# A change to a kernel

A Trainium2 kernel in raw Bass. Each change is traced through the code before it is run; then its result is given, and at the end why.

## The inputs

From the reference program:

~~~python
D_MODEL = 2048
BATCH = 1
SEQ = 256
DEPTH = 1
DEC_BATCH = 8
DEC_SEQ = 4
PAST_LEN = 2048
PAGE_SIZE = 128
A_HEADS = 8
A_DK = 128
A_DV = 128
A_KEY_WIDTH = A_HEADS * A_DK
A_WIDTH = A_HEADS * A_DV
HGRN_CHUNK = 64
B_HEADS = 16
B_KV_HEADS = 4
B_GROUP = B_HEADS // B_KV_HEADS
B_HD = 64
B_WIDTH = B_HEADS * B_HD
B_KV_WIDTH = B_KV_HEADS * B_HD
WINDOW = 128
ATTN_SCALE = 1.0 / math.sqrt(B_HD)
NEG_LOGIT = -1e30
LB_FLOOR = 1e-20
N_BUCKETS = 32
MAX_DISTANCE = 128
MIX_WIDTH = A_WIDTH + B_WIDTH
SPLIT_POINTS = (A_KEY_WIDTH,
                2 * A_KEY_WIDTH,
                2 * A_KEY_WIDTH + A_WIDTH,
                2 * A_KEY_WIDTH + 2 * A_WIDTH,
                2 * A_KEY_WIDTH + 2 * A_WIDTH + B_WIDTH,
                2 * A_KEY_WIDTH + 2 * A_WIDTH + B_WIDTH + B_KV_WIDTH)
IN_WIDTH = 2 * A_KEY_WIDTH + 2 * A_WIDTH + B_WIDTH + 2 * B_KV_WIDTH
D_FF = ((8 * D_MODEL // 3 + 255) // 256) * 256
RMS_EPS = 1e-6
_drawn_inputs = setup_inputs
def setup_inputs(seed: int = 0) -> dict:
    key = jax.random.key(seed)
    ks = jax.random.split(key, 20)
    w = min(WINDOW, PAST_LEN)
    def nrm(k, shape, scale):
        return scale * jax.random.normal(k, shape, jnp.float32)
    return {
        'x_prompt': nrm(ks[0], (BATCH, SEQ, D_MODEL), 1.0),
        'x_sample': nrm(ks[1], (DEC_BATCH, DEC_SEQ, D_MODEL), 1.0),
        'cache_k': nrm(ks[2], (DEPTH, DEC_BATCH, w, B_KV_HEADS, B_HD), 1.0),
        'cache_v': nrm(ks[3], (DEPTH, DEC_BATCH, w, B_KV_HEADS, B_HD), 1.0),
        'state_hgrn': nrm(ks[4], (DEPTH, DEC_BATCH, A_HEADS, A_DK, A_DV), 0.5),
        'norm_mix': 1.0 + nrm(ks[5], (DEPTH, D_MODEL), 0.02),
        'w_in': nrm(ks[6], (DEPTH, D_MODEL, IN_WIDTH), D_MODEL ** -0.5),
        'lower_bounds': 1.0 + nrm(ks[7], (DEPTH, A_KEY_WIDTH), 0.1),
        'hgrn_norm': 1.0 + nrm(ks[8], (DEPTH, A_DV), 0.02),
        'q_norm': 1.0 + nrm(ks[9], (DEPTH, B_HD), 0.02),
        'k_norm': 1.0 + nrm(ks[10], (DEPTH, B_HD), 0.02),
        'attn_sinks': nrm(ks[11], (DEPTH, B_HEADS), 0.5),
        'rel_bias_table': nrm(ks[12], (N_BUCKETS, B_HEADS), 0.5),
        'w_out': nrm(ks[13], (DEPTH, MIX_WIDTH, D_MODEL), MIX_WIDTH ** -0.5),
        'norm_ffn': 1.0 + nrm(ks[14], (DEPTH, D_MODEL), 0.02),
        'w_gate': nrm(ks[15], (DEPTH, D_MODEL, D_FF), D_MODEL ** -0.5),
        'w_up': nrm(ks[16], (DEPTH, D_MODEL, D_FF), D_MODEL ** -0.5),
        'w_down': nrm(ks[17], (DEPTH, D_FF, D_MODEL), D_FF ** -0.5),
    }
def setup_inputs(seed=0):
    import zlib
    import numpy as np
    out = dict(_drawn_inputs(seed))
    spreads = {}
    factors = {'hgrn_norm': 6.212, 'q_norm': 26.227, 'attn_sinks': 82.73, 'norm_ffn': 4.018}
    for name, (base, spread) in spreads.items():
        noise = np.random.default_rng([zlib.crc32(name.encode()), seed]).standard_normal(out[name].shape)
        drawn = base * np.exp(spread * noise) if base else spread * noise
        out[name] = __import__('jax').numpy.asarray(drawn.astype(out[name].dtype))
    for name, factor in factors.items():
        out[name] = (out[name] * factor).astype(out[name].dtype)
    return out
~~~

## The kernel

This version passes the check below. Parts that the changes do not touch are left out, as marked.

~~~python
import math
from contextlib import ExitStack
import numpy as np
import concourse.bass as bass
from concourse import mybir
F32 = mybir.dt.float32
F32R = mybir.dt.float32r
U8 = mybir.dt.uint8
ALU = mybir.AluOpType
ACT = mybir.ActivationFunctionType
AX = mybir.AxisListType
P = 128
D = 2048
KD = D // P
TP = 256
NB, LB = 8, 4
TS = NB * LB
T = TP + TS
NTT = 3
AH = 8
BH, KVH, G, HD = 16, 4, 4, 64
WIN = 128
F = 5632
# ... lines 24 to 32 left out
S_F, S_Q, S_I, S_G, S_O, S_O2, S_FFN = 12, 20, 28, 36, 44, 52, 60
FC = 4
NCH = F // (FC * P)
GU, DN = 2 * FC, 4
N_SLABS = S_FFN + NCH * (GU + DN)
RAW, WH, WL = 3, 3, 2
# ... lines 39 to 44 stand in the diff
S_LV = 29
S_VT = 30
S_SM = 32
# ... lines 48 to 60 left out
    ident = np.eye(P, dtype=np.float32)
# ... lines 62 to 67 left out
    small = np.concatenate([ident, pair_win, whole_win, own], axis=1)
# ... lines 69 to 80 left out
    early = np.zeros((P, 384 + LB * P), np.float32)
# ... lines 82 to 84 left out
def layer_kernel(nc, x_prompt, x_sample, cache_k, cache_v, state_hgrn, norm_mix, w_in, lower_bounds, hgrn_norm,
# ... lines 86 to 95 left out
    with ExitStack() as ctx:
        def sb(name, shape, dt=F32):
            return ctx.enter_context(nc.sbuf_tensor(name, shape, dt))
        def sem(name):
            return ctx.enter_context(nc.semaphore(name))
# ... lines 101 to 103 left out
        act_h = sb("act_h", [P, KD, T], F32R)
        act_l = sb("act_l", [P, KD, T], F32R)
# ... lines 106 to 111 left out
        reg_a = sb("reg_a", [P, 3072])
        reg_t = sb("reg_t", [P, 2016])
        small = sb("small", [P, 264])
# ... lines 115 to 120 left out
        ones = sb("ones", [P, P])
        ident = small[:, 0:128]
# ... lines 123 to 125 left out
        xT = reg_x[:, :].rearrange("p (k t) -> p k t", k=KD)
        xtok = reg_qkf[:, 0:NTT * D].rearrange("p (j d) -> p j d", j=NTT)
# ... lines 128 to 130 left out
        tmp = reg_t[:, :].rearrange("p (n t) -> p n t", t=T)
# ... lines 132 to 138 left out
        v_cache = reg_x[:, 2048:4096].rearrange("p (b c) -> p b c", b=NB)
        k_tok = reg_x[:, 4096:4608].rearrange("p (j c) -> p j c", j=2)
# ... lines 141 to 147 stand in the diff
        s_new_t = reg_t[0:TS, 576:1600].rearrange("p (b m) -> p b m", b=NB)
        s_out = reg_x[:, 640:896].rearrange("p (m t) -> p m t", m=8)
        s_bias = reg_t[:, 1600:1732]
# ... lines 151 to 153 left out
        early = reg_a[:, 0:896]
        table = reg_a[0:33, 896:912]
        by_dist = reg_a[0:BH, 912:1296]
        sink_col = reg_a[0:BH, 1296:1297]
# ... lines 158 to 169 left out
        rstd2 = tmp[:, 6, :]
        acc = [ctx.enter_context(nc.psum_tensor(f"acc{i}", [P, 512], F32)) for i in range(4)]
# ... lines 172 to 177 stand in the diff
        low_done = sem("low_done")
# ... lines 179 to 184 left out
        sq_done = sem("sq_done")
# ... lines 186 to 203 left out
        lut_done = sem("lut_done")
        lut_copied = sem("lut_copied")
# ... lines 206 to 209 left out
        sc_biased = sem("sc_biased")
# ... lines 211 to 215 left out
        pt_copied = sem("pt_copied")
        pv_done = sem("pv_done")
        mixh_done = sem("mixh_done")
        mixl_done = sem("mixl_done")
        vc_in = sem("vc_in")
        kc_in = [sem("kc_in0"), sem("kc_in1")]
        kc_t = sem("kc_t")
        kc_copied = sem("kc_copied")
        kn_copied = sem("kn_copied")
        qr_zero = sem("qr_zero")
        sb_new = sem("sb_new")
        qr_done = sem("qr_done")
        ss_done = sem("ss_done")
# ... lines 229 to 251 left out
        at_zero = sem("at_zero")
# ... lines 253 to 258 left out
        s0_new = sem("s0_new")
# ... lines 260 to 268 left out
        h_ssq = sem("h_ssq")
# ... lines 270 to 275 left out
        x_added = sem("x_added")
        sq2_done = sem("sq2_done")
        ssq2_done = sem("ssq2_done")
# ... lines 279 to 281 left out
        rstd2_done = sem("rstd2_done")
# ... lines 283 to 288 left out
        down_added = sem("down_added")
        yt_done = sem("yt_done")
        yt_copied_a = sem("yt_copied_a")
        yt_copied_v = sem("yt_copied_v")
        y_out = sem("y_out")
# ... lines 294 to 308 left out
        def gu_slab(c):
            return S_FFN + 8 * c if isinstance(c, int) and c < 2 else S_FFN + 8 * c + 4 * (c - 1)
# ... lines 311 to 325 left out
        def _(sp):
# ... lines 327 to 344 left out
            def down(c, cs):
                for i in range(DN):
                    src = w_down[bass.ds(c * (FC * P), FC * P), 512 * i:512 * i + 512]\
# ... lines 348 to 357 stand in the diff
                pool.dma_start(gains[:, 1, :], norm_ffn.rearrange("o (k p) -> p (o k)", p=P)).then_inc(consts_in, 16)
                for half in range(2):
                    rows = slice(HD * half, HD * half + HD)
                    pool.dma_start(head_g[rows, 0:1], q_norm.rearrange("o d -> d o")).then_inc(consts_in, 16)
                    pool.dma_start(head_g[rows, 1:2], k_norm.rearrange("o d -> d o")).then_inc(consts_in, 16)
# ... lines 363 to 366 left out
                pool.dma_start(table[0:N_BUCKETS, :], rel_bias_table).then_inc(early_in, 16)
                pool.dma_start(sink_col, attn_sinks.rearrange("o h -> h o")).then_inc(early_in, 16)
            pool.wait_ge(ones_set, 1)
            nc.gpsimd.memset(table[32:33, :], NEG).then_inc(at_zero, 1)
# ... lines 371 to 377 stand in the diff
            for h in range(BH):
                pool.dma_start(bias_rows[h:h + 1], by_dist[h:h + 1, :].unsqueeze(1).broadcast_to([1, P, 384]))\
                    .then_inc(lut_out, 16)
            pool.wait_ge(lut_out, 16 * BH)
# ... lines 382 to 395 left out
            for n in range(2 * KVH):
# ... lines 397 to 407 left out
                if n == 1:
# ... lines 409 to 411 left out
                    for b in range(NB):
                        rows = slice(LB * b, LB * b + LB)
                        out_dma(pool, sample_k[0, b, WIN - LB:WIN].rearrange("s k d -> s (k d)"), k_tok[rows, 1, :])
                        out_dma(pool, sample_v[0, b, WIN - LB:WIN].rearrange("s k d -> s (k d)"), v_tok[rows, 2, :])
            pool.wait_ge(sc_biased, 2 * KVH)
# ... lines 417 to 427 stand in the diff
            def load_state(h):
                pool.dma_start(s0[:, h % 2], state_hgrn[0, :, h].rearrange("b k v -> k b v")).then_inc(s0_in[h % 2], 16)
            pool.wait_ge(mixl_done, 2 * KVH + 1)
# ... lines 431 to 453 left out
            for i in range(AH // 2):
                pool.wait_ge(ps_copied, i + 1)
# ... lines 456 to 461 stand in the diff
            seq = [0]
# ... lines 463 to 479 left out
            def root(n, rows):
                act.wait_ge(ms_done, n)
                nc.scalar.activation(rows, rows, ACT.Sqrt).then_inc(rt_done, 1)
# ... lines 483 to 540 left out
            def exps(n):
                j = n % 2
                cols = slice(0, 2 * WIN) if j else slice(WIN, 2 * WIN)
                act.wait_ge(sc_max, n + 1)
                nc.scalar.activation(st[:, n % 2, 2, :], st[:, n % 2, 2, :], ACT.Exp)
                for h in range(G):
                    sc = scores[:, n % 2, h, cols]
                    ins = nc.scalar.activation(sc, sc, ACT.Exp, bias=st[:, n % 2, 1, h:h + 1],
                                               accum_out=st[:, n % 2, 3, h:h + 1])
                ins.then_inc(sc_exp, 1)
            def probs_copy(n):
# ... lines 552 to 558 left out
                ins.then_inc(pt_copied, 1)
            def out_high(n):
# ... lines 561 to 567 stand in the diff
# ... lines 568 to 625 left out
            def h_squares(heads):
# ... lines 627 to 629 left out
                for h in heads:
                    if h >= 2:
                        act.wait_ge(h_ssq, h - 1)
                    nc.scalar.activation(sig[:, h % 2, :], q_a[:, h, :], ACT.Square).then_inc(h_sq, 1)
            def h_high(heads):
# ... lines 635 to 651 stand in the diff
# ... lines 652 to 655 left out
# ... lines 656 to 665 stand in the diff
                    k_halves()
# ... lines 667 to 678 stand in the diff
# ... lines 679 to 694 left out
                if s == S_HN - 1:
# ... lines 696 to 708 stand in the diff
                    n = c * FC + t
                    if not up:
                        act.wait_ge(gate_scaled, n + 1)
                        nc.scalar.activation(tmp[:, 2 + t % 2, :], tmp[:, t % 2, :], ACT.Silu).then_inc(gate_silu, 1)
# ... lines 713 to 722 left out
# ... lines 723 to 741 stand in the diff
# ... lines 742 to 751 left out
            def mean_square(rows, ps, width, n):
                nc.vector.tensor_scalar(rows, ps, 1.0 / width, EPS, ALU.mult, ALU.add).then_inc(ms_done, 1)
                dve.wait_ge(rt_done, n)
            def norm1():
# ... lines 756 to 762 stand in the diff
# ... lines 763 to 775 left out
            def lower_bound():
# ... lines 777 to 781 left out
                link(nc.vector.tensor_tensor(e, e, r, ALU.mult))
# ... lines 783 to 796 stand in the diff
# ... lines 797 to 841 left out
            def softmax_back(n):
                dve.wait_ge(sc_exp, n + 1)
                link(nc.vector.tensor_tensor(st[:, n % 2, 3, :], st[:, n % 2, 3, :], st[:, n % 2, 2, :], ALU.add))
                nc.vector.reciprocal(st[:, n % 2, 4, :], st[:, n % 2, 3, :]).then_inc(sc_inv, 1)
            def out_low(n):
# ... lines 847 to 853 stand in the diff
                dve.wait_ge(qr_zero, 2)
# ... lines 855 to 869 stand in the diff
                if n == 0:
                    dve.wait_ge(sb_new, NB)
                    dve.wait_ge(pt_done, 2 * KVH)
                ps = mx[:, n, 0:3 * NK].rearrange("p (b s) -> p b s", b=3)[:, 0:nb, :]
                nc.vector.tensor_tensor(s_scores[:, b0:b0 + nb, 0:WIN], ps[:, :, 0:WIN],
                                        s_bias[:, 0:WIN].unsqueeze(1).broadcast_to([P, nb, WIN]), ALU.add)
                nc.vector.tensor_tensor(s_scores[:, b0:b0 + nb, WIN:NK], ps[:, :, WIN:NK],
                                        s_bias_new[:, b0:b0 + nb, :], ALU.add).then_inc(ss_biased, 1)
# ... lines 878 to 944 left out
            def new_states(h):
                dve.wait_ge(s0_in[h % 2], 16 * (h // 2 + 1))
                for half in range(2):
                    dve.wait_ge(sm_st, 2 * h + half + 1)
                    for b in range(4 * half, 4 * half + 4):
                        s = s0[:, h % 2, b, :]
                        ins = nc.vector.scalar_tensor_tensor(
                            out=s, in0=s, scalar=f_a[:, h, TP + LB * b:TP + LB * b + 1],
                            in1=mx[:, 2 + half, P * (b % 4):P * (b % 4) + P], op0=ALU.mult, op1=ALU.add)
                    ins.then_inc(s0_new, 1)
# ... lines 955 to 992 left out
            def gained_low(m):
                dve.wait_ge(xgh_done, m + 1)
                nc.vector.tensor_tensor(act_l[:, m, :], tmp[:, 2 + m % 4, :], act_h[:, m, :].bitcast(F32),
# ... lines 996 to 1033 stand in the diff
                    h_out(range(4 * (s - S_HN - 2), 4 * (s - S_HN - 1)))
# ... lines 1035 to 1040 left out
            for m in range(KD):
# ... lines 1042 to 1053 stand in the diff
                    t, up = divmod(i, 2)
# ... lines 1055 to 1076 left out
            def ahead(s, slot, units):
# ... lines 1078 to 1085 stand in the diff
                            dve.wait_ge(down_added, 16 * c - 15 + m)
                        dve.wait_ge(unit_done, units_ffn(c, i, True) - 3 + n)
                        nc.vector.tensor_tensor(xT[:, m, :], acc[n][:, 0:T], xT[:, m, :], ALU.add)\
# ... lines 1089 to 1100 stand in the diff
            def x_transpose(k):
                if k >= 4:
                    pe.wait_ge(sq_done, k - 3)
                for j in range(NTT):
                    rows = P if j < 2 else TS
# ... lines 1106 to 1108 left out
            def x_ssq(k):
                pe.wait_ge(sq_done, k + 1)
# ... lines 1111 to 1136 stand in the diff
                out = acc[bank][:, 0:T]
                for i in range(k):
                    ready(i)
                    mm(out, w_h[:, i, cols], a_hi[:, i, :], start=(i == 0), stop=False)
                    mm(out, w_h[:, i, cols], a_lo[:, i, :], start=False, stop=False)
                between()
                for i in range(k):
                    ins = mm(out, w_l[:, i, cols], a_hi[:, i, :], start=False, stop=(i == k - 1))
                ins.then_inc(unit_done, 1)
# ... lines 1146 to 1170 left out
            def prompt_scores(n):
                k, j = divmod(n, 2)
                width = 2 * WIN if j else WIN
# ... lines 1174 to 1184 stand in the diff
                    ins = mm(mx[:, par, 256 * gg:256 * gg + width], reg_g[half, 2 * k + gg, P * j:P * j + P],
                             k_both[half, k, 0:width], start=True, stop=True)
                ins.then_inc(sc_done, 1)
            def probs_transpose(n):
# ... lines 1189 to 1194 stand in the diff
                for blk in range(1 - j, 2):
                    for h in range(G):
                        ins = nc.tensor.transpose(mx[:, 2 + blk, P * h:P * h + P],
                                                  scores[:, n % 2, h, P * blk:P * blk + P], ident)
                ins.then_inc(pt_done, 1)
# ... lines 1200 to 1238 stand in the diff
                        ins = nc.tensor.transpose(mx[0:TS, 2 * n + 1, P * (b % 4):P * (b % 4) + P],
                                                  s_scores[:, b, WIN:NK], ident)
                    ins.then_inc(sp_t, 1)
            def sampled_out():
                pe.wait_ge(sp_copied, 2)
                pe.wait_ge(vc_in, 16)
                out = mx[0:HD, 0, :].rearrange("p (k b m) -> p k b m", k=KVH, b=NB)
                for k in range(KVH):
                    mm(out[:, k], v_tok[0:TS, 2, HD * k:HD * k + HD], s_new_t[:, :, 32 * k:32 * k + 16],
                       start=True, stop=True)
                    for b in range(NB):
                        ins = mm(out[:, k, b], v_cache[:, b, HD * k:HD * k + HD], s_probs_t[:, b, 32 * k:32 * k + 16],
                                 start=False, stop=True, skip_group_check=True)
                ins.then_inc(so_done, 1)
            def level(lv):
                pe.wait_ge(lv_next, lv) if lv else None
                if lv == 0:
                    pe.wait_ge(q_made, AH)
                    pe.wait_ge(k_made, AH)
# ... lines 1258 to 1263 stand in the diff
                        h, j = 2 * b + i // 2, i % 2
# ... lines 1265 to 1273 left out
            def mixer_banks_free(s):
                if s > S_VT:
                    pe.wait_ge(v_tokd, min(s - S_VT, AH))
                if s > S_SM:
# ... lines 1278 to 1284 stand in the diff
                for b in range(2):
# ... lines 1286 to 1290 left out
            def levels_kept(s):
                if s >= S_LV:
                    n = min(s - S_LV, 8)
                    pe.wait_ge(lv_kept, lv_units_through(n) if n < 8 else lv_units_through(7) + 2)
            def v_transpose(h):
                levels_kept(S_VT + h)
                pe.wait_ge(i_copied, h + 1)
                for j in range(NTT):
                    rows = P if j < 2 else TS
                    ins = nc.tensor.transpose(mx[0:rows, 0, P * j:P * j + P], iT[:, h % 2, P * j:P * j + rows], ident)
                ins.then_inc(v_t, 1)
            def sampled_head(h):
                levels_kept(S_SM + h)
# ... lines 1304 to 1310 stand in the diff
                mm(mx[:, 1, 0:TS], v_a[0:TS, 2, P * h:P * h + P], a_s[:, h, :], start=True, stop=True)
                for b in range(NB):
# ... lines 1313 to 1320 stand in the diff
                       start=True, stop=True).then_inc(sm_st, 1)
# ... lines 1322 to 1355 left out
            def h_broadcast(heads):
                pe.wait_ge(h_rowsd, 1)
                pe.wait_ge(ps_copied, AH // 2)
                for h in heads:
# ... lines 1360 to 1384 stand in the diff
                    cross()
# ... lines 1386 to 1388 left out
                if s in (S_HN, S_HN + 1):
# ... lines 1390 to 1403 stand in the diff
                    sampled_head(s - S_SM)
# ... lines 1405 to 1426 left out
            for s in range(S_FFN):
# ... lines 1428 to 1437 left out
                    def between():
                        in_the_middle(s)
                        low_parts(True)
                    passes(s % 4, s, KD, slice(0, P), act_h, act_l, ready, between)
                else:
# ... lines 1443 to 1447 left out
                    for n in range(2):
# ... lines 1449 to 1451 left out
                        passes(u % 4, s, 8, slice(P * n, P * n + P), a_hi, a_lo, lambda i: None,
# ... lines 1453 to 1460 stand in the diff
                    bank = bank_gu(cs, i)
# ... lines 1462 to 1468 left out
                    else:
                        pe.wait_ge(down_added, 16 * (c - 2) + 12 + i + 1)
                    s = gu_slab(c) + i
                    pe.wait_ge(high_done, s + 1)
# ... lines 1473 to 1480 stand in the diff
                for i in range(DN):
                    s = dn_slab(c) + i
                    pe.wait_ge(high_done, s + 1)
                    for n in range(4):
# ... lines 1485 to 1487 left out
                        elif isinstance(c, int) and c == NCH - 1:
                            pe.wait_ge(down_added, 16 * (c - 1) + 12 + n + 1)
                        else:
                            pe.wait_ge(inner_done if n % 2 else gate_scaled, (c + 1) * FC + 2 + n // 2 + 1)
# ... lines 1492 to 1511 stand in the diff
    return 4 * lv + min(lv, 3) + b
# ... lines 1513 to 1537 left out
~~~

## The check

Each version is built for the chip and then run in the instruction-level simulator with its race detector on. The run must end, and the outputs must be finite and agree with the reference within bounds. A version can fail by a data race, a semaphore race, a deadlock, NaN or inf, wrong values, a read of memory that it has not written, or a refusal by the build. The simulator fills memory that was never written with NaN and refuses most reads of bytes that still belong to an earlier tile.

## Change 1, to the kernel above

~~~diff
--- before.py
+++ after.py
@@ -39,6 +39,7 @@
 SLAB = 2048
 U_O = 44
 U_FFN = U_O + 32
+S_LUT = 4
 S_QKN = 12
 S_AT = 14
 S_SA = 24
@@ -141,7 +142,8 @@
         NK = WIN + TS
         s_scores = reg_a[:, 0:NB * NK].rearrange("p (b s) -> p b s", b=NB)
         s_bias_new = reg_a[:, 1280:1536].rearrange("p (b s) -> p b s", b=NB)
-        k_cache = reg_a[:, 1536:2048].rearrange("p (n c) -> p n c", n=2)
+        k_cache = [reg_a[:, 1536:2048].rearrange("p (n c) -> p n c", n=2),
+                   reg_t[:, 576:1088].rearrange("p (n c) -> p n c", n=2)]
         q_rows = reg_a[:, 2048:3072].rearrange("p (k b m) -> p k b m", k=KVH, b=NB)
         kT_cache = reg_x[:, 0:4 * NK].rearrange("p (n c s) -> p n c s", n=2, c=2)
         s_probs_t = reg_x[:, 1024:2048].rearrange("p (b m) -> p b m", b=NB)
@@ -172,6 +174,7 @@
         mx = ctx.enter_context(nc.psum_tensor("mx", [P, 4, 512], F32))
         x_in = sem("x_in")
         consts_in = sem("consts_in")
+        small_in = sem("small_in")
         early_in = sem("early_in")
         raw_in = [sem(f"raw_in{i}") for i in range(RAW)]
         high_done = sem("high_done")
@@ -348,10 +351,17 @@
                         .rearrange("(k p) n -> p k n", p=P)
                     load(dn_slab(c) + i, dn_slab(cs) + i, src, FC)
             ffn_walk(sp, gate_up, down)
+            for q in range(4):
+                cols = slice(512 * q, 512 * q + 512)
+                sp.wait_ge(yt_copied_a, 2 * q + 2)
+                sp.wait_ge(yt_copied_v, q + 1)
+                for j in range(2):
+                    sp.dma_start(y_prompt[0, P * j:P * j + P, cols], xtok[:, j, cols]).then_inc(y_out, 16)
+                sp.dma_start(y_sample.rearrange("b l d -> (b l) d")[:, cols], xtok[0:TS, 2, cols]).then_inc(y_out, 16)
+            sp.wait_ge(y_out, 16 * 12)
         @block.gpsimd
         def _(pool):
             nc.gpsimd.memset(ones[:], 1.0).then_inc(ones_set, 1)
-            pool.dma_start(small[:, :], c_small).then_inc(consts_in, 16)
             pool.dma_start(masks_f, c_masks).then_inc(early_in, 16)
             with nc.allow_non_contiguous_dma(reason="gains, a few KB"):
                 pool.dma_start(gains[:, 0, :], norm_mix.rearrange("o (k p) -> p (o k)", p=P)).then_inc(consts_in, 16)
@@ -371,7 +381,7 @@
             pool.wait_ge(at_zero, 1)
             pool.wait_ge(xt_copied, KD)
             pool.dma_start(x_spill, reg_x[:, :]).then_inc(spilled, 16)
-            pool.wait_ge(consts_in, 16 * 10)
+            pool.wait_ge(small_in, 16)
             nc.gpsimd.tensor_copy(head_rows.rearrange("p (c d) -> p c d", d=HD),
                                   ident[0:32, 0:20].unsqueeze(2).broadcast_to([32, 20, HD])).then_inc(rows_spread, 1)
             pool.wait_ge(lut_copied, 1)
@@ -417,11 +427,12 @@
             pool.wait_ge(pt_done, 2 * KVH)
             nc.gpsimd.memset(q_rows, 0.0).then_inc(qr_zero, 1)
             nc.gpsimd.memset(s_bias_new, NEG).then_inc(qr_zero, 1)
-            for b in range(NB):
-                if b >= 2:
-                    pool.wait_ge(kc_t, b - 1)
-                pool.dma_start(k_cache[:, b % 2, :], cache_k[0, b].rearrange("s k d -> s (k d)"))\
-                    .then_inc(kc_in[b % 2], 16)
+            for i in range(NB // 2):
+                if i >= 2:
+                    pool.wait_ge(kc_t, i - 1)
+                for n in range(2):
+                    pool.dma_start(k_cache[i % 2][:, n, :], cache_k[0, 2 * i + n].rearrange("s k d -> s (k d)"))\
+                        .then_inc(kc_in[i % 2], 16)
             pool.wait_ge(so_copied, 2)
             nc.gpsimd.memset(reg_a[:, :], 0.0).then_inc(at_zero, 1)
             nc.gpsimd.memset(a_s, 0.0).then_inc(at_zero, 1)
@@ -456,6 +467,16 @@
                 pool.dma_start(prompt_state[0, 0, 2 * i:2 * i + 2].rearrange("h k v -> k h v"), st_p)\
                     .then_inc(ps_out, 16)
             pool.wait_ge(ps_out, 16 * AH // 2)
+            pool.wait_ge(h_ssq, AH)
+            for m in range(KD):
+                pool.wait_ge(x_added, 17 + m)
+                if m >= 2:
+                    pool.wait_ge(sq2_done, 2 * m - 1)
+                nc.gpsimd.tensor_tensor(tmp[:, 1 if m else 0, :], xT[:, m, :], xT[:, m, :], ALU.mult)\
+                    .then_inc(sq2_done, 1)
+                if m:
+                    pool.wait_ge(sq2_done, 2 * m)
+                    nc.gpsimd.tensor_tensor(tmp[:, 0, :], tmp[:, 0, :], tmp[:, 1, :], ALU.add).then_inc(sq2_done, 1)
             pool.wait_ge(outs, 16 * n_outs[0])
         @block.scalar
         def _(act):
@@ -561,7 +582,7 @@
                 k, j = divmod(n, 2)
                 act.wait_ge(pv_done, n + 1)
                 nc.scalar.activation(mix_h[:, 2 * k:2 * k + 2, P * j:P * j + P],
-                                     mx[:, 0, 0:256].rearrange("p (m t) -> p m t", m=2), ACT.Copy).then_inc(mixh_done, 1)
+                                     mx[:, 2, 0:256].rearrange("p (m t) -> p m t", m=2), ACT.Copy).then_inc(mixh_done, 1)
             def q_to_rows():
                 act.wait_ge(qr_zero, 2)
                 for k in range(KVH):
@@ -635,17 +656,13 @@
                 for h in heads:
                     act.wait_ge(h_gated, h + 1)
                     nc.scalar.activation(act_h[:, h, :], q_a[:, h, :], ACT.Copy).then_inc(hh_done, 1)
-            def x2_tile(m):
-                act.wait_ge(x_added, 17 + m)
-                if m >= 2:
-                    act.wait_ge(ssq2_done, m - 1)
-                nc.scalar.activation(tmp[:, m % 2, :], xT[:, m, :], ACT.Square).then_inc(sq2_done, 1)
             def x2_high(m):
                 act.wait_ge(xg_done, m + 1)
                 act.wait_ge(unit_done, U_FFN)
                 nc.scalar.activation(act_h[:, m, :], tmp[:, 2 + m % 4, :], ACT.Copy).then_inc(xgh_done, 1)
             def raw_count(s, slot):
                 return (s - slot % RAW) * 16 // RAW + 16
+            act.dma_start(small[:, :], c_small).then_inc(small_in, 16)
             x_tiles()
             root(1, tmp[:, 6, :])
             high(0, 0, None)
@@ -656,10 +673,10 @@
             for s in range(S_FFN):
                 if 0 <= s - S_AT - 2 < 8:
                     out_high(s - S_AT - 2)
+                if 0 <= s - S_AT < 8:
+                    exps(s - S_AT)
                 if 0 <= s - S_AT - 1 < 8:
                     probs_copy(s - S_AT - 1)
-                if 0 <= s - S_AT < 8:
-                    exps(s - S_AT)
                 if s == S_QKN - 1:
                     root(2, norm_rows)
                 if s == S_QKN:
@@ -667,12 +684,12 @@
                     token_major()
                 if s == S_SA - 1:
                     q_to_rows()
-                if s == S_SA + 1:
+                if s == S_SA + 2:
                     s_exps()
-                if s == S_SA + 2:
+                if s == S_SA + 3:
                     s_probs_copy(0)
                     s_probs_copy(1)
-                if s == S_SA + 3:
+                if s == S_SA + 4:
                     s_out_copy()
                 if 0 <= s - S_PO < 4:
                     prompt_out_copy(2 * (s - S_PO))
@@ -696,13 +713,9 @@
                     h_squares(range(0, 2))
                 if s + WH < S_FFN + GU:
                     high(s + WH, s + WH, units_through(s))
-                if s >= S_O2:
-                    for m in (2 * (s - S_O2), 2 * (s - S_O2) + 1):
-                        x2_tile(m)
             for m in range(KD):
                 x2_high(m)
-                if m == 3:
-                    root(4, rstd2)
+            root(4, rstd2)
             def gate_up(c, cs):
                 for i in range(GU):
                     t, up = divmod(i, 2)
@@ -723,19 +736,15 @@
             def down(c, cs):
                 for i in range(DN):
                     ahead(dn_slab(c) + i, dn_slab(cs) + i, units_ffn(c, i, True))
+            def y_copies(q):
+                act.wait_ge(yt_done, q + 1)
+                for j in (0, 2):
+                    rows = P if j < 2 else TS
+                    nc.scalar.activation(xtok[0:rows, j, 512 * q:512 * q + 512], mx[0:rows, j, :], ACT.Copy)\
+                        .then_inc(yt_copied_a, 1)
             ffn_walk(act, gate_up, down)
-            for n in range(0, 12, 2):
-                j, q = divmod(n, 4)
-                rows = P if j < 2 else TS
-                act.wait_ge(yt_done, n + 1)
-                nc.scalar.activation(xtok[0:rows, j, 512 * q:512 * q + 512], mx[0:rows, n % 4, :], ACT.Copy)\
-                    .then_inc(yt_copied_a, 1)
-            act.wait_ge(yt_copied_a, 6)
-            act.wait_ge(yt_copied_v, 6)
-            act.dma_start(y_sample.rearrange("b l d -> (b l) d"), xtok[0:TS, 2, :]).then_inc(y_out, 16)
-            for j in range(2):
-                act.dma_start(y_prompt[0, P * j:P * j + P, :], xtok[:, j, :]).then_inc(y_out, 16)
-            act.wait_ge(y_out, 48)
+            for q in range(4):
+                y_copies(q)
         @block.vector
         def _(dve):
             seq = [0]
@@ -756,7 +765,7 @@
                 dve.wait_ge(ssq_done, KD)
                 mean_square(tmp[:, 6, :], acc[0][:, 0:T], D, 1)
                 link(nc.vector.reciprocal(tmp[:, 6, :], tmp[:, 6, :]))
-                dve.wait_ge(consts_in, 16 * 10)
+                dve.wait_ge(consts_in, 16 * 9)
                 def xn_low(k):
                     dve.wait_ge(acth_done, k + 1)
                     nc.vector.tensor_tensor(act_l[:, k, :], tmp[:, 2 + k % 4, :], act_h[:, k, :].bitcast(F32),
@@ -783,14 +792,14 @@
                 link(nc.vector.tensor_tensor(e, e, e, ALU.subtract))
                 link(nc.vector.tensor_scalar(x, e, LB_FLOOR, None, ALU.max))
                 link(nc.vector.tensor_scalar(d, e, -1.0, 1.0, ALU.mult, ALU.add))
-            def bias_tables():
+            def bias_by_distance():
                 dve.wait_ge(lut_done, 1)
                 nc.vector.tensor_copy(by_dist, mx[0:BH, 3, 0:384]).then_inc(lut_copied, 1)
+            def bias_of_rows():
                 dve.wait_ge(lut_done, 2)
-                nc.vector.tensor_copy(s_bias, mx[:, 3, 384:384 + 128 + LB] if False else mx[:, 2, 0:132])
+                nc.vector.tensor_copy(s_bias, mx[:, 2, 0:132])
                 nc.vector.tensor_copy(head_g[:, 3:4], mx[:, 2, 132:133]).then_inc(lut_copied, 1)
                 link(nc.vector.tensor_scalar(head_g[:, 0:1], head_g[:, 0:1], SCALE, None, ALU.mult))
-                dve.wait_ge(early_in, 64)
                 nc.vector.tensor_copy(masks[:, :], masks_f).then_inc(masks_done, 1)
             def evacuate(s):
                 ps = acc[s % 4][:, 0:T]
@@ -847,7 +856,7 @@
                 k, j = divmod(n, 2)
                 dve.wait_ge(mixh_done, n + 1)
                 nc.vector.tensor_tensor(mix_l[:, 2 * k:2 * k + 2, P * j:P * j + P],
-                                        mx[:, 0, 0:256].rearrange("p (m t) -> p m t", m=2),
+                                        mx[:, 2, 0:256].rearrange("p (m t) -> p m t", m=2),
                                         mix_h[:, 2 * k:2 * k + 2, P * j:P * j + P].bitcast(F32),
                                         ALU.subtract).then_inc(mixl_done, 1)
             def s_bias_place():
@@ -855,15 +864,14 @@
                 for b in range(NB):
                     nc.vector.tensor_copy(s_bias_new[:, b, LB * b:LB * b + LB], s_bias[:, WIN:WIN + LB])\
                         .then_inc(sb_new, 1)
-            def keys_copy(b):
-                dve.wait_ge(kc_t, b + 1)
-                if b == 0:
+            def keys_copy(i):
+                dve.wait_ge(kc_t, i + 1)
+                if i == 0:
                     dve.wait_ge(sc_biased, 2 * KVH)
-                if b >= 2:
-                    dve.wait_ge(ss_done, b - 1)
-                nc.vector.tensor_copy(kT_cache[:, b % 2, :, 0:WIN],
-                                      mx[:, 3, 256 * (b % 2):256 * (b % 2) + 256].rearrange("p (c s) -> p c s", c=2))\
-                    .then_inc(kc_copied, 1)
+                else:
+                    dve.wait_ge(ss_done, 2 * i)
+                nc.vector.tensor_copy(kT_cache[:, :, :, 0:WIN],
+                                      mx[:, 3, :].rearrange("p (n c s) -> p n c s", n=2, c=2)).then_inc(kc_copied, 1)
             def s_bias_add(n):
                 b0, nb = 3 * n, min(3, NB - 3 * n)
                 dve.wait_ge(ss_done, b0 + nb)
@@ -996,38 +1004,43 @@
                                         ALU.subtract).then_inc(xgl_done, 1)
             norm1()
             lower_bound()
-            bias_tables()
             low(1, 1, None)
             for s in range(S_FFN):
+                if 0 <= s - S_AT < 8:
+                    softmax_front(s - S_AT)
                 if 0 <= s - S_AT - 2 < 8:
                     out_low(s - S_AT - 2)
                 if 0 <= s - S_AT < 8:
-                    softmax_front(s - S_AT)
                     softmax_back(s - S_AT)
                 if s == S_QKN - 1:
                     qk_rows()
                 if s == S_QKN:
                     qk_norm()
+                if s == S_LUT:
+                    bias_by_distance()
+                if s == S_LUT + 1:
+                    bias_of_rows()
                 if s == S_SA - 1:
                     s_bias_place()
-                if s == S_SA:
-                    for b in range(NB):
-                        keys_copy(b)
-                        if b in (3, 6):
-                            s_bias_add(b // 3 - 1)
+                if S_SA <= s <= S_SA + 1:
+                    keys_copy(2 * (s - S_SA))
+                    keys_copy(2 * (s - S_SA) + 1)
+                if s == S_SA + 1:
+                    s_bias_add(0)
+                if s == S_SA + 2:
+                    s_bias_add(1)
                     s_bias_add(2)
-                if s == S_SA + 1:
                     s_softmax_front()
                     s_softmax_back()
-                if s == S_SA + 3:
+                if s == S_SA + 4:
                     s_out_low()
+                if 0 <= s - S_SM - 1 < AH:
+                    new_states(s - S_SM - 1)
                 if 0 <= s - S_LV < 8:
                     level_merge(s - S_LV)
                     next_level(s - S_LV)
                 if s == S_LV + 8:
                     cross_copy()
-                if 0 <= s - S_SM < AH:
-                    new_states(s - S_SM)
                 if s == S_HN + 1:
                     h_norm_rows()
                 if s in (S_HN + 2, S_HN + 3):
@@ -1042,12 +1055,11 @@
                 gained(m)
                 if m >= 2:
                     gained_low(m - 2)
-                if m == 3:
-                    dve.wait_ge(ssq2_done, KD)
-                    mean_square(rstd2, mx[:, 0, 0:T], D, 4)
-                    nc.vector.reciprocal(rstd2, rstd2).then_inc(rstd2_done, 1)
             gained_low(KD - 2)
             gained_low(KD - 1)
+            dve.wait_ge(ssq2_done, 1)
+            mean_square(rstd2, mx[:, 0, 0:T], D, 4)
+            nc.vector.reciprocal(rstd2, rstd2).then_inc(rstd2_done, 1)
             dve.wait_ge(rstd2_done, 1)
             def gate_up(c, cs):
                 for i in range(GU):
@@ -1078,8 +1090,13 @@
                 if isinstance(s, int) and s + WL >= N_SLABS:
                     return
                 low(s + WL, slot + WL, units)
+            def y_copy(q):
+                dve.wait_ge(yt_done, q + 1)
+                nc.vector.tensor_copy(xtok[:, 1, 512 * q:512 * q + 512], mx[:, 1, :]).then_inc(yt_copied_v, 1)
             def down(c, cs):
                 for i in range(DN):
+                    if i and isinstance(c, int) and c == NCH - 1:
+                        y_copy(i - 1)
                     for n in range(4):
                         m = 4 * i + n
                         if not (isinstance(c, int) and c == 0):
@@ -1089,12 +1106,7 @@
                             .then_inc(down_added, 1)
                     ahead(dn_slab(c) + i, dn_slab(cs) + i, units_ffn(c, i, True))
             ffn_walk(dve, gate_up, down)
-            for n in range(1, 12, 2):
-                j, q = divmod(n, 4)
-                rows = P if j < 2 else TS
-                dve.wait_ge(yt_done, n + 1)
-                nc.vector.tensor_copy(xtok[0:rows, j, 512 * q:512 * q + 512], mx[0:rows, n % 4, :])\
-                    .then_inc(yt_copied_v, 1)
+            y_copy(3)
         @block.tensor
         def _(pe):
             mm = nc.tensor.matmul
@@ -1111,26 +1123,26 @@
                 mm(acc[0][:, 0:T], ones[:, :], tmp[:, k % 2, :], start=(k == 0), stop=(k == KD - 1))\
                     .then_inc(ssq_done, 1)
             pe.wait_ge(x_in, 48)
-            pe.wait_ge(consts_in, 16 * 10)
+            pe.wait_ge(small_in, 16)
             pe.wait_ge(ones_set, 1)
             for k in range(KD + 2):
                 if k < KD:
                     x_transpose(k)
                 if k >= 2:
                     x_ssq(k - 2)
-            pe.wait_ge(early_in, 64)
-            pe.wait_ge(at_zero, 1)
-            pe.wait_ge(sq_done, KD)
-            mm(mx[0:BH, 3, 0:384], table[:, :], early[0:33, 0:384], start=True, stop=True).then_inc(lut_done, 1)
-            pe.wait_ge(lut_copied, 1)
-            for l in range(LB):
-                mm(mx[:, 2, 0:132], early[0:BH, 384 + P * l:384 + P * l + P], by_dist[:, 127 - l:127 - l + 132],
-                   start=(l == 0), stop=(l == LB - 1))
-            for l in range(LB):
-                ins = mm(mx[:, 2, 132:133], early[0:BH, 384 + P * l:384 + P * l + P], sink_col,
-                         start=(l == 0), stop=(l == LB - 1))
-            ins.then_inc(lut_done, 1)
-            pe.wait_ge(lut_copied, 2)
+            def bias_by_distance():
+                pe.wait_ge(early_in, 64)
+                pe.wait_ge(at_zero, 1)
+                mm(mx[0:BH, 3, 0:384], table[:, :], early[0:33, 0:384], start=True, stop=True).then_inc(lut_done, 1)
+            def bias_of_rows():
+                pe.wait_ge(lut_copied, 1)
+                for l in range(LB):
+                    mm(mx[:, 2, 0:132], early[0:BH, 384 + P * l:384 + P * l + P], by_dist[:, 127 - l:127 - l + 132],
+                       start=(l == 0), stop=(l == LB - 1))
+                for l in range(LB):
+                    ins = mm(mx[:, 2, 132:133], early[0:BH, 384 + P * l:384 + P * l + P], sink_col,
+                             start=(l == 0), stop=(l == LB - 1))
+                ins.then_inc(lut_done, 1)
             def passes(bank, slot, k, cols, a_hi, a_lo, ready, between):
                 w_h = wh[:, slot % WH, :].rearrange("p (k c) -> p k c", k=k)
                 w_l = wl[:, slot % WL, :].rearrange("p (k c) -> p k c", k=k)
@@ -1174,11 +1186,8 @@
                 if n == 0:
                     pe.wait_ge(k_copied, 8)
                     pe.wait_ge(vk_tok, 3)
-                if n >= 2:
-                    pe.wait_ge(mixl_done, n - 1)
+                else:
                     pe.wait_ge(sc_biased, n)
-                elif n == 1:
-                    pe.wait_ge(sc_biased, 1)
                 for g in range(G):
                     par, gg = g % 2, g // 2
                     half = slice(HD * par, HD * par + HD)
@@ -1189,6 +1198,7 @@
                 j = n % 2
                 pe.wait_ge(sc_probs, n + 1)
                 if n:
+                    pe.wait_ge(mixl_done, n - 1) if n > 1 else None
                     pe.wait_ge(pt_copied, n)
                 else:
                     pe.wait_ge(vk_tok, 3)
@@ -1200,39 +1210,35 @@
             def prompt_out(n):
                 k, j = divmod(n, 2)
                 pe.wait_ge(pt_copied, n + 1)
-                if n:
-                    pe.wait_ge(mixl_done, n)
-                pe.wait_ge(sc_biased, min(n + 2, 2 * KVH))
                 for g in range(G):
                     par, gg = g % 2, g // 2
                     for blk in range(1 - j, 2):
-                        ins = mm(mx[HD * par:HD * par + HD, 0, P * gg:P * gg + P],
+                        ins = mm(mx[HD * par:HD * par + HD, 2, P * gg:P * gg + P],
                                  v_tok[:, j - 1 + blk, HD * k:HD * k + HD],
                                  probs_t[:, blk, 2 * par + gg, :], start=(blk == 1 - j), stop=(blk == 1))
                 ins.then_inc(pv_done, 1)
-            def sampled_scores():
-                def keys(b):
-                    pe.wait_ge(kc_in[b % 2], 16 * (b // 2 + 1))
-                    if b:
-                        pe.wait_ge(kc_copied, b)
-                    for c in range(2):
-                        ins = nc.tensor.transpose(mx[:, 3, 256 * (b % 2) + P * c:256 * (b % 2) + P * c + P],
-                                                  k_cache[:, b % 2, P * c:P * c + P], ident)
+            def sampled_scores(i):
+                if i == 0:
+                    pe.wait_ge(pt_copied, 2 * KVH)
+                    pe.wait_ge(mixl_done, 2 * KVH)
+                    pe.wait_ge(qr_done, 16)
+                    pe.wait_ge(kn_copied, 2)
+                else:
+                    pe.wait_ge(kc_copied, i)
+                    for b in (2 * i - 2, 2 * i - 1):
+                        for k in range(KVH):
+                            ins = mm(mx[32 * k:32 * k + 32, b // 3, NK * (b % 3):NK * (b % 3) + NK],
+                                     q_rows[:, k, b, :], kT_cache[:, b % 2, k // 2, :], start=True, stop=True)
+                        ins.then_inc(ss_done, 1)
+                if i < NB // 2:
+                    pe.wait_ge(kc_in[i % 2], 32 * (i // 2 + 1))
+                    for n in range(2):
+                        for c in range(2):
+                            ins = nc.tensor.transpose(mx[:, 3, 256 * n + P * c:256 * n + P * c + P],
+                                                      k_cache[i % 2][:, n, P * c:P * c + P], ident)
                     ins.then_inc(kc_t, 1)
-                pe.wait_ge(pt_copied, 2 * KVH)
-                pe.wait_ge(mixl_done, 2 * KVH)
-                pe.wait_ge(qr_done, 16)
-                pe.wait_ge(kn_copied, 2)
-                for b in range(NB):
-                    keys(b)
-                    pe.wait_ge(kc_copied, b + 1)
-                    for k in range(KVH):
-                        ins = mm(mx[32 * k:32 * k + 32, b // 3, NK * (b % 3):NK * (b % 3) + NK], q_rows[:, k, b, :],
-                                 kT_cache[:, b % 2, k // 2, :], start=True, stop=True)
-                    ins.then_inc(ss_done, 1)
             def sampled_probs():
                 pe.wait_ge(ss_probs, 1)
-                pe.wait_ge(kc_copied, NB)
                 for n in range(2):
                     for b in range(4 * n, 4 * n + 4):
                         nc.tensor.transpose(mx[:, 2 * n, P * (b % 4):P * (b % 4) + P], s_scores[:, b, 0:WIN], ident)
@@ -1258,6 +1264,8 @@
                     pe.wait_ge(so_copied, 2)
                 mixer_banks_free(S_LV + lv)
                 for b in range(4):
+                    if b == 2 and S_LV + lv > S_SM:
+                        pe.wait_ge(s0_new, 2 * (S_LV + lv - S_SM))
                     if lv:
                         pe.wait_ge(lv_kept, lv_unit(lv - 1, 4 if b == 0 and lv <= 3 else b) + 1)
                     for i in range(4):
@@ -1278,7 +1286,6 @@
                     n = min(s - S_SM, AH)
                     pe.wait_ge(kt_copied, n)
                     pe.wait_ge(sm_oc, n)
-                    pe.wait_ge(s0_new, 2 * n)
             def cross():
                 pe.wait_ge(lv_next, 8)
                 mixer_banks_free(S_LV + 8)
@@ -1304,7 +1311,6 @@
                 if h:
                     pe.wait_ge(sm_oc, h)
                     pe.wait_ge(kt_copied, h)
-                    pe.wait_ge(s0_new, 2 * h)
                 nc.tensor.transpose(mx[0:TS, 1, 128:256], k_a[:, h, TP:T], ident)
                 pe.wait_ge(v_tokd, h + 1)
                 pe.wait_ge(s0_in[h % 2], 16 * (h // 2 + 1))
@@ -1313,8 +1319,12 @@
                     ins = mm(mx[:, 1, LB * b:LB * b + LB], s0[:, h % 2, b, :], q_a[:, h, TP + LB * b:TP + LB * b + LB],
                              start=False, stop=True, skip_group_check=True)
                 ins.then_inc(sm_o, 1)
+            def sampled_states(h):
+                levels_kept(S_SM + 1 + h)
                 pe.wait_ge(kt_copied, h + 1)
                 pe.wait_ge(v_owned, h + 1)
+                if h:
+                    pe.wait_ge(s0_new, 2 * h)
                 for half in range(2):
                     mm(mx[:, 2 + half, :], kt_s[:, h % 2, :],
                        v_own[:, h % 2, 4 * half:4 * half + 4, :].rearrange("p b v -> p (b v)"),
@@ -1360,25 +1370,24 @@
                     if h >= 3:
                         pe.wait_ge(h_normed, h - 2)
                     mm(mx[:, 1 + h % 3, 0:T], ident[0:32, 2 * h:2 * h + 1].broadcast_to([32, P]), h_rows, start=True, stop=True).then_inc(h_bc, 1)
-            def x2_ssq(m):
-                pe.wait_ge(sq2_done, m + 1)
-                mm(mx[:, 0, 0:T], ones[:, :], tmp[:, m % 2, :], start=(m == 0), stop=(m == KD - 1))\
-                    .then_inc(ssq2_done, 1)
+            def x2_ssq():
+                pe.wait_ge(sq2_done, 2 * KD - 1)
+                mm(mx[:, 0, 0:T], ones[:, :], tmp[:, 0, :], start=True, stop=True).then_inc(ssq2_done, 1)
             def at_start(s):
+                if s == S_LUT:
+                    bias_by_distance()
+                if s == S_LUT + 1:
+                    bias_of_rows()
                 if s == S_QKN:
                     qk_broadcast()
+                if 0 <= s - S_AT < 8:
+                    prompt_scores(s - S_AT)
                 if 0 <= s - S_AT - 2 < 8:
                     prompt_out(s - S_AT - 2)
-                if 0 <= s - S_AT - 1 < 8:
-                    probs_transpose(s - S_AT - 1)
-                if 0 <= s - S_AT < 8:
-                    prompt_scores(s - S_AT)
-                if s == S_SA:
-                    sampled_scores()
-                if s == S_SA + 2:
-                    sampled_probs()
-                if s == S_SA + 3:
-                    sampled_out()
+                if S_SA <= s <= S_SA + 2:
+                    sampled_scores(2 * (s - S_SA))
+                if 0 <= s - S_SM - 1 < AH:
+                    sampled_states(s - S_SM - 1)
                 if 0 <= s - S_LV < 8:
                     level(s - S_LV)
                 if s == S_LV + 8:
@@ -1390,14 +1399,19 @@
                     h_squares(range(4 * (s - S_HN), 4 * (s - S_HN) + 2))
                 if s in (S_HN + 2, S_HN + 3):
                     h_broadcast(range(4 * (s - S_HN - 2), 4 * (s - S_HN - 2) + 2))
-                if s > S_O2:
-                    x2_ssq(2 * (s - S_O2) - 2)
-                    x2_ssq(2 * (s - S_O2) - 1)
             def in_the_middle(s):
                 if 2 <= s < 12:
                     qk_squares(s - 2)
                 if s == S_QKN:
                     token_major()
+                if 0 <= s - S_AT - 1 < 8:
+                    probs_transpose(s - S_AT - 1)
+                if S_SA <= s <= S_SA + 1:
+                    sampled_scores(2 * (s - S_SA) + 1)
+                if s == S_SA + 3:
+                    sampled_probs()
+                if s == S_SA + 4:
+                    sampled_out()
                 if 0 <= s - S_VT < AH:
                     v_transpose(s - S_VT)
                 if 0 <= s - S_SM < AH:
@@ -1453,8 +1467,6 @@
                                lambda: low_parts(n == 0))
                         if n == 0:
                             in_the_middle(s)
-            x2_ssq(KD - 2)
-            x2_ssq(KD - 1)
             def gate_up(c, cs):
                 for i in range(GU):
                     t, up = divmod(i, 2)
@@ -1473,8 +1485,22 @@
                     def ready(k):
                         if isinstance(c, int) and c == 0 and i == 0:
                             pe.wait_ge(xgl_done, k + 1)
-                    passes(bank, gu_slab(cs) + i, KD, slice(0, P), act_h, act_l, ready,
-                           lambda: pe.wait_ge(low_done, s + 1))
+                    def between():
+                        if isinstance(c, int) and c == 0 and i == 0:
+                            x2_ssq()
+                        pe.wait_ge(low_done, s + 1)
+                    passes(bank, gu_slab(cs) + i, KD, slice(0, P), act_h, act_l, ready, between)
+            def y_group(q):
+                pe.wait_ge(down_added, 16 * (NCH - 1) + 4 * q + 4)
+                if q:
+                    pe.wait_ge(yt_copied_a, 2 * q)
+                    pe.wait_ge(yt_copied_v, q)
+                for j in range(NTT):
+                    rows = P if j < 2 else TS
+                    for i in range(4):
+                        ins = nc.tensor.transpose(mx[0:rows, j, P * i:P * i + P], xT[:, 4 * q + i, P * j:P * j + rows],
+                                                  ident)
+                ins.then_inc(yt_done, 1)
             def down(c, cs):
                 half = FC * (cs % 2)
                 pe.wait_ge(innerl_done, FC * c + FC)
@@ -1492,20 +1518,10 @@
                         passes(n, dn_slab(cs) + i, FC, slice(P * n, P * n + P), mix_h[:, half:half + FC, :],
                                mix_l[:, half:half + FC, :], lambda k: None,
                                lambda: pe.wait_ge(low_done, s + 1) if n == 0 else None)
+                        if n == 1 and i and isinstance(c, int) and c == NCH - 1:
+                            y_group(i - 1)
             ffn_walk(pe, gate_up, down)
-            for n in range(12):
-                j, q = divmod(n, 4)
-                rows = P if j < 2 else TS
-                if j == 0:
-                    pe.wait_ge(down_added, 16 * (NCH - 1) + 4 * q + 4)
-                elif n % 2:
-                    pe.wait_ge(yt_copied_v, (n - 4) // 2 + 1)
-                else:
-                    pe.wait_ge(yt_copied_a, (n - 4) // 2 + 1)
-                for i in range(4):
-                    ins = nc.tensor.transpose(mx[0:rows, n % 4, P * i:P * i + P], xT[:, 4 * q + i, P * j:P * j + rows],
-                                              ident)
-                ins.then_inc(yt_done, 1)
+            y_group(3)
 def bank_gu(c, i):
     return i % 4
 def lv_unit(lv, b):
~~~

### Trace

1. Hunks in order.
 - `S_LUT = 4`.
 - `k_cache` becomes two buffers, reg_a 1536:2048 and reg_t 576:1088.
 - `small_in` is split from `consts_in`.
 - The y output goes to SP by column quarter.
 - The pool's key load goes in pairs.
 - The pool squares x for norm 2 into tmp 0 and 1.
 - `out_high`/`out_low` read mx bank 2 instead of bank 0.
 - `x2_tile` goes, and `root(4)` moves after `x2_high`.
 - ACT and DVE reorder their attention steps; sampled steps move one slab later.
 - Bias tables move to slabs 4 and 5.
 - `keys_copy` copies pairs.
 - `prompt_scores` and `prompt_out` lose their `mixl_done` waits, and `probs_transpose` gets one.
 - `sampled_states` is split off `sampled_head`.
 - `x2_ssq` becomes one matmul.
 - `y_group`/`y_copy` go inside the last down chunk.

2. Constants. `consts_in` had ten DMAs; `small` left it, so nine remain, which matches `16 * 9`. `small` now arrives by `act.dma_start(...).then_inc(small_in, 16)`. PE waits `small_in` before its first transpose and the pool waits it before reading `ident`. Closed for the printed readers.

3. Bias tables. PE at slab 4 waits `early_in` 64 and `at_zero` 1 and writes bank 3. DVE at slab 4 waits `lut_done` 1. PE at slab 5 waits `lut_copied` 1. Does the dropped DVE wait on `early_in` leave `masks_f` unordered? DVE waits `lut_done` 2, which PE raises after its own `early_in` 64, so the order carries over. The dropped `sq_done` KD wait is covered by `x_ssq(15)`, which waits `sq_done` 16. The bank that `qk_squares` uses and the place of `masks_f` are left out, so those overlaps stay open.

4. Attention schedule. With S_AT = 14, slab s runs as follows.
 - PE at start: `prompt_scores(s-14)`, then `prompt_out(s-16)`.
 - PE in the middle: `probs_transpose(s-15)`.
 - ACT: `out_high(s-16)`, `exps(s-14)`, `probs_copy(s-15)`.
 - DVE: `softmax_front(s-14)`, `out_low(s-16)`, `softmax_back(s-14)`.

5. Banks. Scores use `mx[:, par, ...]`, banks 0 and 1. `prompt_out` writes bank 2, columns 0:256. `probs_transpose` writes `mx[:, 2 + blk, ...]` for `blk in range(1 - j, 2)`: even n uses bank 3 only, odd n uses banks 2 and 3. Scores and outputs therefore no longer share a bank, but outputs now share bank 2 with odd transposes. Dropping `mixl_done` from `prompt_scores` is right; bank 2 needs its own guard.

6. Suspicion: does `probs_transpose(n)` wait for the readers of `prompt_out(n-1)`? Take slab 16. At start PE does `prompt_out(0)`, writing bank 2 and raising `pv_done` to 1. ACT `out_high(0)` waits `pv_done` 1 and reads `mx[:, 2, 0:256]`. DVE `out_low(0)` waits `mixh_done` 1, reads the same bytes and raises `mixl_done` to 1. In the middle of slab 16 PE does `probs_transpose(1)`, j = 1, blk 0 and 1, so it overwrites all 512 columns of bank 2. Its waits are `sc_probs` 2, `pe.wait_ge(mixl_done, n - 1) if n > 1 else None`, which is nothing for n = 1, and `pt_copied` 1.

7. Can those waits carry the order? `pt_copied` 1 comes from `probs_copy(0)` in ACT slab 15, before `out_high(0)` in ACT slab 16. `sc_probs` 2 follows the inverse from `softmax_back(1)`, in DVE slab 15, also before `out_low(0)` in DVE slab 16. The line raising `sc_probs` is left out, but work for probabilities of n = 1 has no printed tie to `out_low(0)`.

8. Do the ordinary slab waits help? `between` calls `in_the_middle(s)` before `low_parts(True)`, so the low-half wait of slab 16 comes after the transposes. `low(s + WL)` with WL = 2 means that slab 16's low half is made in DVE slab 14 anyway. The high half of slab 16 is made in ACT slab 13 (`high(s + WH)`). The acc bank rotates over four slabs, so its reuse concerns slab 12. None reaches ACT or DVE work of slab 16.

9. Middle trip: n = 3, slab 18. `prompt_out(2)` is issued at the start; its readers finish at `mixl_done` 3. The wait asks for 2. Last odd trip: n = 7, slab 22, `prompt_out(6)` finishes at `mixl_done` 7 and the wait asks for 6. The count is one short every time: n - 1 was the right number where `prompt_scores(n)` followed `prompt_out(n-2)`, but the transpose comes one slab later.

10. `prompt_out(m)` against `out_low(m-1)`: both use bank 2, columns 0:256. `prompt_out` now waits only `pt_copied` m+1. `probs_copy(m)` follows `out_high(m-1)` in ACT slab m+15, which covers the ACT read. `out_low(m-1)` is in DVE slab m+15 after `softmax_front(m+1)`, while `prompt_scores(m+2)` in PE slab m+16 waits `sc_biased` m+2. The line raising it is left out; if it is in `softmax_front(m+1)`, it precedes `out_low(m-1)` and gives no order. This is a second place, less sure than step 6.

11. The Trainium skill's PSUM page says a TensorE write and a ScalarE or VectorE read of one bank and quadrant at the same time is a collision, that the hardware does not arbitrate, and that semaphores must guard banks. Program order on PE gives nothing against the reads of another engine.

12. Sampled keys. Pair i uses `k_cache[i % 2]`; the DMA for i = 2 waits `kc_t` 1, raised after both transposed keys of pair 0. PE waits 32 per pair, all of the increments outstanding on that semaphore. Buffer 1 overlaps `s_new_t`, whose transposes come after all key transposes in PE order. `keys_copy(i)` waits `ss_done` 2i, covering kT_cache reuse. DVE runs `keys_copy` 0 to 3 in slabs 24 and 25, matching PE's calls. Closed.

13. Norm 2. Pool increments reach 1 + 2·15 = 31 = `2 * KD - 1`; for m, tmp 1 is rewritten after `sq2_done` 2m-1. PE waits 31. DVE finishes every `gained_low` before waiting `ssq2_done` 1, so PE's `xgl_done` waits are met first. No cycle.

14. Output. `y_group(i-1)` runs after n = 1 of down i and waits `down_added` of group i-1, which DVE has added before `y_copy(i-1)` blocks. ACT copies two tiles and DVE one per q, matching `2 * q + 2` and `q + 1`. The y DMAs total 12 and the wait is 16·12. No cycle.

15. Weighing. The first fault met is in slab 16: `probs_transpose(1)` overwrites bank 2 with nothing ordering it after `out_high(0)` and `out_low(0)`, repeated at n = 3, 5 and 7 because the count is one short. Step 10 is a weaker second. Wrong values could follow, but the race detector should report the unordered bank accesses first. Forecast: a data race on PSUM bank 2.

Verdict before the run: it fails with a data race (chance of passing: 8 in 100).

### Result

The version failed with a data race.

~~~text
PsumBankConflict: PSUM bank conflict (core 0): PE WRITE(mx) and the earlier Activation READ(mx) both use PSUM bank 6, partitions 0-31, and nothing orders them: the earlier instruction is Activation instruction #125 and engine PE is only synchronized with Activation instructions through #121.
Prior Instruction I-973 : ACT Activation wait:S[pv_done]>=1 out=[dt.float32r@mix_h_set:[[2304, 128], [288, 2], [1, 128]]] in=[dt.float32@mx_set+1024:[[2048, 128], [1, 256]], 0, 1, 0] func=ActivationFunctionType.Copy  update:S[mixh_done]++1
Current Instruction I-4917 :  PE Matmult wait:S[pt_copied]>=1 out=[dt.float32@mx_set+1024:[[2048, 128], [1, 128]]] in=[dt.float32@small_set:[[264, 128], [1, 128]], dt.float32@reg_a_set+1024:[[3072, 128], [1, 128]]] start_tensor_calc=True stop_tensor_calc=True is_transpose=True tile_size=(128, 128) tile_position=(0, 0) 
~~~

## Trying a fix

Step 6 found this fault: I-973 is `out_high(0)`, Activation #125, and I-4917 opens `probs_transpose(1)` in bank 2, the message's bank 6. PE is synchronized only through #121. The repair needs `mixl_done` n before every later transpose, covering both readers and step 10's place.

~~~diff
--- before.py
+++ after.py
@@ -1199,5 +1199,5 @@
                 pe.wait_ge(sc_probs, n + 1)
                 if n:
-                    pe.wait_ge(mixl_done, n - 1) if n > 1 else None
+                    pe.wait_ge(mixl_done, n)
                     pe.wait_ge(pt_copied, n)
                 else:
~~~

Count n is raised by `out_low(n-1)`, which follows `out_high(n-1)`, so both reads of bank 2 end before the transposes. `prompt_out(n)` comes later on PE and inherits the order. No cycle appears: `prompt_out(n-1)` and `prompt_scores(n+1)` are issued at the start of the same slab, before the wait. The remaining risk is a second fault in left-out lines, such as the users of reg_t under the new key buffer. A pass is more likely than not. Chance of passing: 75 in 100.

The patched version deadlocked.

~~~text
DeadlockException: Deadlock detected!
simulate(): machine quiescent with 17 timeline(s) still parked — deadlock:
  core 0 I-1205: parked on SemWait { wait: SyncWait { sync_type: semaphore, id: 179, ant_name: Some("v_t"), wait_mode: sem_ge_imm, wait_value: Some(4), wait_reg: None }, receive_overhead_ns: 8 }
  core 0 I-1206: parked on DeviceAcquire { device: Engine { engine: Activation, component: WAIT_STAGE }, role: OTHER, parts: DeviceParts { mask: 65535, mode: 0 } }
  core 0 I-1208: parked on DeviceAcquire { device: Engine { engine: Activation, component: WAIT_STAGE }, role: OTHER, parts: DeviceParts { mask: 65535, mode: 0 } }
  core 0 I-1209: parked on DeviceAcquire { device: Engine { engine: Activation, component: WAIT_STAGE }, role: OTHER, parts: DeviceParts { mask: 65535, mode: 0 } }
[cut]
~~~

### A second try, on top of the first

The run shows the first fault gone: the PSUM conflict no longer appears, and a deadlock that it hid shows. The printed part, cut at `[cut]`, has Activation waiting `v_t` for 4, which `v_transpose(3)` raises in the middle of PE's slab 33. PE likely stops at that slab's start. There `sampled_states(0)` calls `levels_kept(S_SM + 1 + h)`, so n is 33 - 29 = 4 and the wait likely counts units of `level(4)`, as the `+ 2` after level 7 suggests. But `at_start` issues `level(4)` after `sampled_states(0)`: PE waits for its own later work. Moving the call below `level` would close another circle, since `level` waits `s0_new` 2, which needs these states. The repair must count the preceding slab's level only, as `sampled_head(h)` does.

~~~diff
--- before.py
+++ after.py
@@ -1321,5 +1321,5 @@
                 ins.then_inc(sm_o, 1)
             def sampled_states(h):
-                levels_kept(S_SM + 1 + h)
+                levels_kept(S_SM + h)
                 pe.wait_ge(kt_copied, h + 1)
                 pe.wait_ge(v_owned, h + 1)
~~~

At slab 33 the wait now covers `level(3)`, issued in slab 32, so PE can pass to the states, `new_states(0)` and then `level(4)`. Banks 2 and 3 stay guarded: earlier levels are kept, and `s0_new` 2h covers the previous head. The circle breaks for each h up to 7. The risk is a further fault in later left-out stages, chiefly the `s0_new` wait dropped from `mixer_banks_free`. A pass is somewhat more likely than not. Chance of passing: 64 in 100.

The patched version passed the check.

The run confirms both edits together: no bank conflict or deadlock remains. The second was not run without the first, nor was the patched version run on a chip. The patch cures both; for even n the wait need only precede `prompt_out(n)`, so an overlap with bank 3's transposes is given up. The second try inferred `lv_units_through`, a left-out line, and the place where PE stops, which the cut message does not show. `sampled_head(h)` makes the same wait one slab earlier in PE's order, where it covers that slab's own work, so the edited wait adds no order and deleting it would do the same. "for each h up to 7": on that reading only h = 0 to 4 blocked; from h = 5 both counts are capped at 8.

## Why change 1 failed

A write must be ordered against every other engine's accesses to its bank and 32-partition quadrant, here after the last earlier read; the message and the Trainium skill's PSUM page give the rule. Before the change, outputs used bank 0 and prompt transposes banks 2 and 3, and `prompt_scores` and `prompt_out` waited on `mixl_done`.

By that page an overlap on a chip raises an error and the colliding reads mostly return wrong data, so a run on a chip could go wrong too (not run).

The second fault has its own rule: an engine must not wait for a count that cannot be reached without its own later instructions. Before the change the states were issued inside `sampled_head`, in the middle of the slab and after its `level`.

The trace in hindsight. The cause was reached in steps 6 and 7, and step 9 gave the count. Step 7 rested on the left-out line that raises `sc_probs`; the message's instruction counts settle that doubt for ACT. Step 10's place was never run alone; in the patched version the wait in `probs_transpose(n)` comes before `prompt_out(n)` in PE's order and covers it. Step 3's overlaps were not traced to an end; the passing run reports none. No step traced `levels_kept(S_SM + 1 + h)`, called at slab start ahead of `level(s - S_LV)`, and the first try's run showed that the program blocks; the forecast of a data race named only the fault that came first.

To carry over. When a result moves to another PSUM bank, list every write to the same quadrants of that bank, the moved one included, in its new place in the slab, and check that the waits ahead of it cover the last earlier access by each other engine, the first trip included. When a step moves to an earlier place in the slab, recount its own waits too, so that none counts work that its engine issues later.
